# A change to a kernel

A Trainium2 kernel in Tile. Each change is traced through the code before it is run; then its result is given, and at the end why.

## The inputs

From the reference program:

~~~python
D_MODEL = 1024
BATCH = 1
SEQ = 2048
DEPTH = 1
N_META = 16
BLOCK = 128
PAD = BLOCK - N_META
HEAD_DIM = 64
SB_HEADS = 8
SB_WIDTH = SB_HEADS * HEAD_DIM
SWA_Q_HEADS = 16
SWA_KV_HEADS = 2
SWA_GROUP = SWA_Q_HEADS // SWA_KV_HEADS
SWA_WIDTH = SWA_Q_HEADS * HEAD_DIM
SWA_KV_WIDTH = SWA_KV_HEADS * HEAD_DIM
WINDOW = 128
ROPE_THETA = 10000.0
RMS_EPS = 1e-6
SPLITS = (SB_WIDTH, SB_WIDTH, SB_WIDTH, SWA_WIDTH, SWA_KV_WIDTH, SWA_KV_WIDTH, SB_WIDTH, SWA_WIDTH, D_MODEL, D_MODEL)
IN_COLS = sum(SPLITS)
kernel_name = "hybrid_stickbreak_swa_sink_gated"
_drawn_inputs = setup_inputs
def setup_inputs(seed: int = 0) -> dict:
    key = jax.random.key(seed)
    ks = jax.random.split(key, 10)
    f32 = jnp.float32
    x = jax.random.normal(ks[0], (BATCH, SEQ, D_MODEL), f32)
    meta_tokens = jax.random.normal(ks[1], (N_META, D_MODEL), f32)
    norm_gain = 1.0 + 0.02 * jax.random.normal(ks[2], (DEPTH, D_MODEL), f32)
    w_in = jax.random.normal(ks[3], (DEPTH, D_MODEL, IN_COLS), f32) * D_MODEL ** -0.5
    w_branch_sb = jax.random.normal(ks[4], (DEPTH, SB_WIDTH, D_MODEL), f32) * SB_WIDTH ** -0.5
    w_branch_swa = jax.random.normal(ks[5], (DEPTH, SWA_WIDTH, D_MODEL), f32) * SWA_WIDTH ** -0.5
    w_out = jax.random.normal(ks[6], (DEPTH, D_MODEL, D_MODEL), f32) * D_MODEL ** -0.5
    attn_sinks = jax.random.normal(ks[7], (DEPTH, SWA_Q_HEADS), f32)
    final_norm_gain = 1.0 + 0.02 * jax.random.normal(ks[8], (D_MODEL,), f32)
    return {"x": x, "meta_tokens": meta_tokens, "norm_gain": norm_gain, "w_in": w_in,
            "w_branch_sb": w_branch_sb, "w_branch_swa": w_branch_swa, "w_out": w_out,
            "attn_sinks": attn_sinks, "final_norm_gain": final_norm_gain}
def setup_inputs(seed=0):
    import zlib
    import numpy as np
    out = dict(_drawn_inputs(seed))
    spreads = {}
    factors = {'meta_tokens': 4.942, 'norm_gain': 8.0, 'attn_sinks': 8.0, 'final_norm_gain': 3.0}
    for name, (base, spread) in spreads.items():
        noise = np.random.default_rng([zlib.crc32(name.encode()), seed]).standard_normal(out[name].shape)
        drawn = base * np.exp(spread * noise) if base else spread * noise
        out[name] = __import__('jax').numpy.asarray(drawn.astype(out[name].dtype))
    for name, factor in factors.items():
        out[name] = (out[name] * factor).astype(out[name].dtype)
    return out
~~~

## The kernel

This version passes the check below. Parts that the changes do not touch are left out, as marked.

~~~python
from contextlib import ExitStack
import concourse.bass as bass
import concourse.tile as tile
from concourse import mybir
from concourse._compat import with_exitstack
F32 = mybir.dt.float32
F32R = mybir.dt.float32r
I32 = mybir.dt.int32
BF16 = mybir.dt.bfloat16
AF = mybir.ActivationFunctionType
ALU = mybir.AluOpType
AX = mybir.AxisListType
PSUM = bass.MemoryType.PSUM
DRAM = bass.MemoryType.DRAM
P = 128
D = 1024
KT = D // P
SEQ = 2048
NM = 16
GT = 512
RW = GT + NM
NB = SEQ // P
EPS = 1e-6
LT = 5
REST = ((11, 14), (16, 18))
PLAIN = 18
XS = 4
QB = 4
MID = 3
XP = (3, 7)
HS = True
SR = (1.05, 1.09)
ULAG = 3
AB = 6
QW = 6.0
C_SBQ, C_SBK, C_SBV, C_SWQ, C_SWK, C_SWV, C_SBZ, C_SWZ, C_GSB, C_GSW = (
    0, 512, 1024, 1536, 2560, 2688, 2816, 3328, 4352, 5376)
def f32(ap):
    return ap.bitcast(F32)
@with_exitstack
def tile_kernel(ctx, tc, x, xt, meta, metat, gain, w_in, w_sb, w_sw, w_out, sinks, fgain,
                cost, sint, ident_c, sel_c, out):
    nc = tc.nc
    V, A, G, T = nc.vector, nc.scalar, nc.gpsimd, nc.tensor
    def DMA(dst, src):
        nc.sync.dma_start(*(t.bitcast(F32) if t.dtype == F32R else t for t in (dst, src)))
    ctx.enter_context(tc.manual_schedule(engines={mybir.EngineType.PE}))
    cp = ctx.enter_context(tc.tile_pool(name="const", bufs=1, side="left"))
    dp = ctx.enter_context(tc.tile_pool(name="dram", bufs=1, space=DRAM))
    pp = ctx.enter_context(tc.tile_pool(name="ps", bufs=1, space=PSUM))
    def ps(tag):
        return pp.tile([P, 512], F32, tag=tag, name="ps_" + tag, bufs={"g": 2, "z": 2, "zm": 1, "t": 2, "o": 1}[tag])
    A.preload_act_table_set("natural_log_exp_and_others")
    ident = cp.tile([P, P], F32, name="ident")
    gn = cp.tile([P, KT], F32, name="gn")
    sel = cp.tile([P, 2, P], I32, name="sel")
    skb = cp.tile([P, 16], F32, name="skb")
    def late_consts():
        for i in range(2):
            DMA(sel[:, i, :], sel_c)
        DMA(skb, sinks.to_broadcast([P, 16]))
    vm = cp.tile([P, 4, P], F32R, name="vm")
    wm = [cp.tile([P, GT], F32R, name=f"wm{i}") for i in range(2)]
    vn = cp.tile([P, 4], F32, name="vn")
    vf = cp.tile([P, 16], F32, name="vf")
    mx = cp.tile([P, KT, 48], F32R, name="mx")
    mcs = cp.tile([P, 40], F32, name="mcs")
    for t in (vm, mx):
        V.memset(f32(t), 0.0)
    def dram(name, shape, dt=F32):
        return dp.tile(shape, dt, tag=name, name=name)
# ... lines 72 to 84 left out
    def split(h, l, src):
        if hsplit[0]:
            A.copy(h, src)
        else:
            G.tensor_scalar(h, src, 1.0, 1.0, op0=ALU.mult, op1=ALU.mult)
        (V if vsplit[0] else G).tensor_tensor(l, src, f32(h), op=ALU.subtract)
    def evac_split(h, l, acc, scale=1.0):
        A.activation(h, acc, AF.Copy, scale=scale)
        V.scalar_tensor_tensor(l, acc, scale, f32(h), op0=ALU.mult, op1=ALU.subtract)
    def rsqrt(r, ssq, pool, mid=lambda: None, t=None):
        V.tensor_scalar(ssq, ssq, 1.0 / D, EPS, op0=ALU.mult, op1=ALU.add)
        A.activation(r, ssq, AF.Ln)
        A.activation(r, r, AF.Exp, scale=-0.5)
        mid()
        if t is None:
            t = pool.tile([P, 4], F32, tag="nwt", name="nwt", bufs=2)[:r.shape[0], :r.shape[1]]
        V.tensor_tensor(t, r, r, op=ALU.mult)
        V.tensor_tensor(t, t, ssq, op=ALU.mult)
        V.tensor_scalar(t, t, -0.5, 1.5, op0=ALU.mult, op1=ALU.add)
        V.tensor_tensor(r, r, t, op=ALU.mult)
# ... lines 105 to 119 left out
    def chain(*gens):
        for g in gens:
            yield from g
    def drain(*gens):
        for _ in chain(*gens):
            pass
    wp = ctx.enter_context(tc.tile_pool(name="w", bufs=1, side="right"))
    kept = {}
    put_off, ready = [], {}
    def load(c0, w=w_in):
        raw = wp.tile([P, KT, P], F32, tag="raw", name="raw", bufs=2)[:, :w.shape[2], :]
        DMA(raw, w[c0 // P])
        return raw
    def weights(c0, w=w_in, raw=None, split=split):
# ... lines 134 to 136 left out
        wh, wl = (wp.tile([P, KT, P], F32R, tag=t, name=t, bufs=3)[:, :n, :] for t in ("wh", "wl"))
# ... lines 138 to 142 left out
        raw = load(c0, w) if raw is None else raw
# ... lines 144 to 152 left out
    def rings():
        lp = cst.enter_context(tc.tile_pool(name="cl", bufs=1, side="left"))
        return lambda dt=F32R: lp.tile([P, GT], dt, tag="L", name="ringl", bufs=32)
# ... lines 156 to 172 left out
    def finish(ringl, osw, first):
        cp = cst.enter_context(tc.tile_pool(name="wb", bufs=1, side="right"))
        banks = iter(range(1 << 30))
        def bank():
            return ps("gzt"[next(banks) % 3])
        def ringr(n, dt=F32R):
            return cp.tile([P, GT], dt, tag=f"R{n}", name="ringr", bufs=16)
        def small(tag, bufs):
            return cp.tile([P, GT], F32, tag=tag, name=tag, bufs=bufs)
        fg = cp.tile([P, D], F32, name="fg")
        DMA(fg, fgain.to_broadcast([P, D]))
        small("gt", 3), ringr(0), ringr(1)
        cp.tile([P, 48], F32, name="padr")
        def project(acc, ws, ox):
            nk = len(ox)
            for k in range(nk):
                (wh, wl), (h, l) = ws, ox[k]
                T.matmul(acc, lhsT=wh[:, k, :], rhs=h, start=k == 0, stop=False)
                T.matmul(acc, lhsT=wh[:, k, :], rhs=l, start=False, stop=False)
                T.matmul(acc, lhsT=wl[:, k, :], rhs=h, start=False, stop=k == nk - 1)
        for half, groups in enumerate(halves):
            part, merged, wo = {}, {}, {}
            def out_weights(k, ch):
                raw = small("a", AB)
                DMA(raw, w_out[0, k * P:(k + 1) * P, ch * GT:(ch + 1) * GT])
                h, l = wo[k, ch] = ringr(ch), ringr(ch)
                A.copy(h, raw)
                V.tensor_tensor(l, raw, f32(h), op=ALU.subtract)
# ... lines 201 to 228 left out
            for g in groups:
                for ts_ in ((0, 1, 2), (3,)) if g == groups[0] else ((0, 1), (2, 3)):
                    res, ssq = {}, {}
                    end = (half, g, ts_[-1]) == (1, groups[1], 3)
                    for ch in range(2):
                        cs = slice(ch * GT, (ch + 1) * GT)
                        for t in ts_:
                            row = g * GT + t * P
                            if ch == 0:
                                res[t] = cp.tile([P, D], F32, tag="xr", name="res", bufs=3)
# ... lines 239 to 248 left out
                            sq = cp.tile([P, GT], mybir.dt.bfloat16, tag="a", name="sq", bufs=AB)
                            if ch == 0:
                                ssq[t] = cp.tile([P, 2], F32, tag="ssq", name="ssq2", bufs=4)
# ... lines 252 to 255 left out
                            if end and t == 3:
                                V.tensor_tensor(r, r, fg[:, cs], op=ALU.mult)
                                if ch == 0:
                                    s0 = cp.tile([P, 1], F32, tag="rs", name="rs2", bufs=4)
                                    V.tensor_scalar(s0, ssq[t][:, 0:1], 1.0 / D, EPS, op0=ALU.mult, op1=ALU.add)
                    for t in ts_:
                        row = g * GT + t * P
                        if end and t == 3:
                            s1 = ssq[t][:, 1:2]
                            rs, u = (cp.tile([P, 1], F32, tag="rs", name="rs2", bufs=4) for _ in range(2))
# ... lines 266 to 278 left out
                        rs = cp.tile([P, 1], F32, tag="rs", name="rs2", bufs=4)
# ... lines 280 to 289 left out
    xp = fst.enter_context(tc.tile_pool(name="x", bufs=1, side="right"))
    tp = fst.enter_context(tc.tile_pool(name="tmp", bufs=1, side="right"))
    xh, xl = {}, {}
    def tmp(dt=F32, rows=P):
        return tp.tile([rows, GT], dt, tag="tmp", name="tmp", bufs=7)
    def ring_x(dt=F32):
        return tp.tile([P, GT], dt, tag="xs", name="xs", bufs=XS)
    def sums():
        return tp.tile([P, 2, 4], F32, tag="ssq", name="ssq", bufs=3)
    def squares(src, rows, n):
        ssq = sums()
        for i in range(n):
            for f in range(2):
                t = ring_x()
                DMA(t[:rows], src[i * rows:(i + 1) * rows, f * GT:(f + 1) * GT])
                A.activation(t[:rows], t[:rows], AF.Square, accum_out=ssq[:rows, f, i:i + 1])
        return ssq
    def scales(ssq, rows, n, tag="rs", mid=lambda: None):
        V.tensor_tensor(ssq[:rows, 0, :n], ssq[:rows, 0, :n], ssq[:rows, 1, :n], op=ALU.add)
        rs = tp.tile([P, 4], F32, tag=tag, name="rs", bufs=2)
        rsqrt(rs[:rows, :n], ssq[:rows, 0, :n], tp, mid)
        return rs
    def spread(rs, rows, n):
        acc = ps("t")
        for i in range(n):
            T.transpose(acc[:, i * rows:(i + 1) * rows], rs[:rows, i:i + 1].to_broadcast([rows, P]), ident[:rows, :rows])
        return acc[:, :n * rows]
    def scale_rows(rs, rb=None):
        if rb is None:
            rb = tp.tile([P, GT], F32, tag="rb", name="rb", bufs=1)
        A.copy(rb, spread(rs, P, 4))
        return rb
    def x_tiles(key, n):
        xh[key] = xp.tile([P, KT, GT], F32R, tag=f"xh{n}", name="xh")
        xl[key] = xp.tile([P, KT, GT], F32R, tag=f"xl{n}", name="xl")
    def normal(g, k, t, rb):
        V.scalar_tensor_tensor(t, t, gn[:, k:k + 1], rb, op0=ALU.mult, op1=ALU.mult)
        A.copy(xh[g][:, k, :], t)
        yield
        V.tensor_tensor(xl[g][:, k, :], t, f32(xh[g][:, k, :]), op=ALU.subtract)
    def prep(g, rs, rb=None):
        x_tiles(g, g % 2)
        if rb is None:
            rb = scale_rows(rs)
        for k in range(KT):
            t = ring_x()
            DMA(t, xt[g, k])
            drain(normal(g, k, t, rb))
    def prep_meta(rs):
        t = ring_x()[:, :KT * NM].rearrange("p (k t) -> p k t", k=KT)
        DMA(t, metat.rearrange("(k p) t -> p k t", p=P))
        rows = spread(rs, NM, 1)
        V.tensor_tensor(t, t, gn.unsqueeze(2).to_broadcast([P, KT, NM]), op=ALU.mult)
        V.tensor_tensor(t, t, rows.unsqueeze(1).to_broadcast([P, KT, NM]), op=ALU.mult)
        yield
        A.copy(mx[:, :, 0:NM], t)
        V.tensor_tensor(mx[:, :, 32:], t, f32(mx[:, :, 0:NM]), op=ALU.subtract)
    def gemm(acc, w, g, pm=None):
        wh, wl = w
        for k in range(KT):
            T.matmul(acc, lhsT=wh[:, k, :], rhs=xh[g][:, k, :], start=k == 0, stop=False)
            T.matmul(acc, lhsT=wh[:, k, :], rhs=xl[g][:, k, :], start=False, stop=False)
            T.matmul(acc, lhsT=wl[:, k, :], rhs=xh[g][:, k, :], start=False, stop=k == KT - 1)
            if k < KT - 1 or pm is not None:
                yield 0.65
        if pm is not None:
            gemm_meta(pm, w)
    def gemm_meta(pm, w):
        for k in range(KT):
            for t in w:
                T.matmul(pm[:48, :P], lhsT=mx[:, k, :], rhs=t[:, k, :], start=k == 0 and t is w[0],
                         stop=k == KT - 1 and t is w[1])
    def meta_sum(pm):
        t = tp.tile([NM, P], F32, tag="ms", name="ms", bufs=2)
        A.copy(t, pm[32:48, :P])
        V.tensor_tensor(t, pm[0:NM, :P], t, op=ALU.add)
        return t
    def meta_cols(ms, bank="zm"):
        tr = ps(bank)
        T.transpose(tr[:, :NM], ms, ident[:NM, :NM])
        return tr[:, :NM]
    def col_tile(w, g, use, first=False, bank="g", mbank="zm"):
        acc = ps(bank)
        pm = ps(mbank) if first else None
        yield from gemm(acc, w, g, pm)
        use(g, acc, None if pm is None else meta_sum(pm))
        yield 0.65
    spare = [False]
    held_ms = {}
    def load_held():
        for p in range(2):
            held_ms[p] = tp.tile([NM, P], F32, tag="msh", name="msh", bufs=2)
            DMA(held_ms[p], msd[p])
        pending.extend(held)
    def low(acc):
        return acc.bitcast(F32R) if spare[0] else tmp(F32R)
    def sb_k(p):
        def use(g, acc, ms):
            h, l = tmp(F32R), low(acc)
            evac_split(h, l, acc)
            for i, t in enumerate((h, l)):
                DMA(kd[p][g][i][:, :GT], t)
            if ms is not None:
                def later():
                    mc = meta_cols(held_ms[p] if p < 2 else ms, "t" if p < 2 else "zm")
                    h, l = tmp(F32R)[:, :NM], tmp(F32R)[:, :NM]
                    A.copy(h, mc)
                    V.tensor_tensor(l, mc, f32(h), op=ALU.subtract)
                    for i, t in enumerate((h, l)):
                        DMA(kd[p][3][i][:, GT:], t)
                pending.append(later)
        return weights(C_SBK + p * P), use, True
    def sb_q(p):
        def use(g, acc, ms):
            h, l = tmp(F32R), low(acc)
            evac_split(h, l, acc, 0.125)
            DMA(qd[p][g][0], h)
            DMA(qd[p][g][1], l)
        return weights(C_SBQ + p * P), use, False
    def to_rows(acc, hv, lv):
        t = tmp()
        A.copy(t, acc)
        def later():
            tr = ps("zm")
            for i in range(4):
                T.transpose(tr[:, i * P:(i + 1) * P], t[:, i * P:(i + 1) * P], ident)
            evac_split(hv, lv, tr.rearrange("p (b a d) -> p b a d", b=4, a=2))
        return later
    def meta_rows(ms, hv, lv):
        mv = ms.rearrange("p (a d) -> p a d", a=2)
        A.copy(hv, mv)
        V.tensor_tensor(lv, mv, f32(hv), op=ALU.subtract)
    pending, soon, late = [], [], []
    def flush(queue):
        todo = queue[:]
        del queue[:]
        for f in todo:
            f()
    def flush_all():
        while soon or late or pending:
            for queue in (soon, late, pending):
                flush(queue)
    def sb_v(p):
        def use(g, acc, ms):
            t, d = tmp(), tmp()
            A.copy(t, acc)
            V.tensor_tensor(d[:, :GT - 1], t[:, 1:], acc[:, :GT - 1], op=ALU.subtract)
            f0 = p % 2 * 8
            A.copy(vf[:, f0 + g % 2 * 4:f0 + g % 2 * 4 + 4], t.rearrange("p (b q) -> p b q", b=4)[:, :, 0])
            def join(nxt):
                V.tensor_tensor(d[:, GT - 1:], nxt, t[:, GT - 1:], op=ALU.subtract)
                if g % 2 == 0:
                    A.copy(vn[:, p:p + 1], t[:, 0:1])
            def rows():
                tr = ps("zm")
                for i in range(4):
                    T.transpose(tr[:, i * P:(i + 1) * P], d[:, i * P:(i + 1) * P], ident)
                if g < 2:
                    vt = wp.tile([P, 4, 2, P], F32R, tag="raw", name="vt", bufs=2)
                else:
                    vt = tp.tile([P, 4, 2, P], F32R, tag="vt", name="vt", bufs=1)
                evac_split(vt[:, :, :, 0:64], vt[:, :, :, 64:128], tr.rearrange("p (b a d) -> p b a d", b=4, a=2))
                DMA(vd[p][g].rearrange("a p b d -> p b a d"), vt)
            def firsts():
                tr = ps("t")
                T.transpose(tr[:8, :P], vf[:, f0:f0 + 8], ident)
                vb = tmp(F32R)
                for i, t in enumerate((vb[:8, :P], vb[:8, P:2 * P])):
                    if i == 0:
                        A.copy(t, tr[:8, :P])
                    else:
                        V.tensor_tensor(t, tr[:8, :P], f32(vb[:8, :P]), op=ALU.subtract)
                    DMA(vm[96 + 8 * i:104 + 8 * i, p], t)
            def meta():
                mc = meta_cols(ms)
                m = tmp()
                mv, md = m[:, :NM + 1], m[:, 32:64]
                G.memset(m[:, NM:64], 0.0)
                A.copy(mv[:, :NM], mc)
                for a in range(2):
                    r = slice(64 * a, 64 * a + 64)
                    V.tensor_tensor(md[r, NM * a:NM * (a + 1)], mv[r, 1:], mv[r, :NM], op=ALU.subtract)
                join(mv[:, 0:1])
                def turned():
                    tr = ps("t")
                    T.transpose(tr[:32, :P], md, ident)
                    A.copy(vm[0:32, p], tr[:32, :P])
                    V.tensor_tensor(vm[64:96, p], tr[:32, :P], f32(vm[0:32, p]), op=ALU.subtract)
                    A.copy(vm[32:64, p], f32(vm[0:32, p]))
                    rows()
                soon.append(turned)
            if ms is None:
                join(vn[:, p:p + 1] if g % 2 else vf[:, f0 + 4:f0 + 5])
            pending.append(rows if ms is None else meta)
            if g % 2 == 0:
                pending.append(lambda: late.append(firsts))
        return weights(C_SBV + p * P), use, "back"
    def gate(c0, dst, silu):
        def use(g, acc, ms):
            e = tmp()
            A.activation(e, acc, AF.Sigmoid)
            if silu:
                V.tensor_tensor(e, acc, e, op=ALU.mult)
            DMA(dst[g], e)
        return weights(c0), use, False
    def sums_of_x(bp, groups):
        g, g2 = groups
        b = {"11": (g, 0), "12": (g2, 0), "21": (g, KT // 2), "22": (g2, KT // 2)}
        q = {n: [t[i][:, k:k + KT // 2, :] for t in (xh, xl)] for n, (i, k) in b.items()}
        for t in ("s4h", "s4l"):
            bp.tile([P, KT // 2, P], F32R, tag=t, name=t, bufs=2)
        for n in ("t4", "t1", "t3", "t2"):
            q[n] = [bp.tile([P, KT // 2, GT], F32R, tag=n + e, name=n + e) for e in "hl"]
        def whole(n, k):
            t = tmp()
            V.tensor_tensor(t, f32(q[n][0][:, k, :]), f32(q[n][1][:, k, :]), op=ALU.add)
            return t
        def parted(n, k, t):
            h, l = (u[:, k, :] for u in q[n])
            A.copy(h, t)
            V.tensor_tensor(l, t, f32(h), op=ALU.subtract)
        ks = range(KT // 2)
        held = [], []
        for k in ks:
            b11, b12, b22 = (whole(n, k) for n in ("11", "12", "22"))
            t3, t1 = ring_x(), ps(("t", "t", "o", "zm")[k])
            V.tensor_tensor(t3, b22, b12, op=ALU.subtract)
            V.tensor_tensor(b22, t3, b11, op=ALU.add)
            parted("t2", k, b22)
            V.tensor_tensor(t1, b12, b11, op=ALU.subtract)
            held[0].append(t1)
            held[1].append(t3)
        yield q
        for n, ts in zip(("t1", "t3"), held):
            for k in ks:
                parted(n, k, ts[k])
        for k in ks:
            b21, (t2h, t2l) = whole("21", k), (f32(t[:, k, :]) for t in q["t2"])
            V.tensor_tensor(b21, b21, t2h, op=ALU.subtract)
            V.tensor_tensor(b21, b21, t2l, op=ALU.subtract)
            parted("t4", k, b21)
        yield q
    def pair_weights(bp, ca, cb, plain, first):
        t1, t3, t2 = ([wp.tile([P, KT, P], F32R, tag=t, name=t, bufs=3) for t in ("wh", "wl")] for _ in range(3))
        t4 = [bp.tile([P, KT // 2, P], F32R, tag=t, name=t, bufs=2) for t in ("s4h", "s4l")]
        lo, hi = slice(0, KT // 2), slice(KT // 2, KT)
        key = w_in.name, ca, cb
        if key in kept:
            for ts, ks in zip((t1, t3, t2, t4), kept[key]):
                for t, k in zip(ts, ks):
                    DMA(t, k)
        else:
            a, b = load(ca), load(cb)
            s = tp.tile([P, KT, P], F32, tag="vt", name="s", bufs=1)
            def parts(hl, t):
                A.copy(hl[0], t)
                V.tensor_tensor(hl[1], t, f32(hl[0]), op=ALU.subtract)
            parts(t1, a)
            V.tensor_tensor(s[:, hi], a[:, lo], b[:, lo], op=ALU.subtract)
            V.tensor_tensor(s[:, lo], b[:, hi], s[:, hi], op=ALU.subtract)
            parts(t3, s)
            V.tensor_tensor(a[:, lo], a[:, lo], s[:, lo], op=ALU.add)
            V.tensor_tensor(a[:, hi], a[:, hi], s[:, lo], op=ALU.subtract)
            parts(t2, a)
            parts(t4, b[:, hi])
            if plain:
                t5 = [(ring_x if first else tmp)(F32R).rearrange("p (k c) -> p k c", k=KT // 2) for _ in range(2)]
                parts(t5, b[:, lo])
                for c in (ca, cb):
                    kept[w_in.name, c] = [dram(f"{e}_{w_in.name}_{c}", [P, KT, P], F32R) for e in "hl"]
                for k, t in zip(kept[w_in.name, ca], t1):
                    DMA(k, t)
                for k, t, u in zip(kept[w_in.name, cb], t5, t4):
                    DMA(k[:, lo], t)
                    DMA(k[:, hi], u)
            else:
                kept[key] = []
                for n, ts in enumerate((t1, t3, t2, t4)):
                    kept[key].append([dram(f"p{n}{e}_{ca}", list(t.shape), F32R) for e, t in zip("hl", ts)])
                    for k, t in zip(kept[key][n], ts):
                        DMA(k, t)
        w = {"22": t4}
        for (n, n2), t in ((("11", "12"), t1), (("s2", "s3"), t3), (("s1", "s4"), t2)):
            w[n], w[n2] = ([u[:, c] for u in t] for c in (lo, hi))
        return w
    def seven(w, b, tag, use, lead):
        def product(acc, n, m, first, last):
            (wh, wl), (bh, bl) = w[n], b[m]
            for k in range(KT // 2):
                for i, (l, r) in enumerate(((wh, bh), (wh, bl), (wl, bh))):
                    T.matmul(acc, lhsT=l[:, k, :], rhs=r[:, k, :], start=first and k == i == 0,
                             stop=k == KT // 2 - 1 and i == 2, skip_group_check=not (first and last))
        a0, p1 = ps("g"), tmp()
        product(a0, "11", "11", True, lead)
        A.copy(p1, a0)
        if lead:
            a3 = ps(tag)
            product(a3, "12", "21", True, True)
            t = tmp()
            V.tensor_tensor(t, a3, p1, op=ALU.add)
            use(0, 0, t)
        yield
        a1, a2 = ps("z"), ps("t")
        u2, u3 = tmp(), tmp()
        product(a1, "s2", "t2", True, False)
        V.tensor_tensor(u2, a1, p1, op=ALU.add)
        if not lead:
            product(a0, "12", "21", False, True)
            use(0, 0, a0)
        a3 = ps(tag)
        product(a2, "s1", "t1", True, False)
        product(a1, "s3", "t3", False, True)
        V.tensor_tensor(u3, a1, p1, op=ALU.add)
        product(a3, "22", "t4", True, True)
        V.tensor_tensor(p1, a2, u3, op=ALU.add)
        V.tensor_tensor(u3, a3, u3, op=ALU.add)
        use(1, 1, p1)
        use(1, 0, u3)
        yield
        product(a2, "s4", "22", False, True)
        V.tensor_tensor(u2, a2, u2, op=ALU.add)
        use(0, 1, u2)
    def gate_pair(bp, ga, gb, groups, q, tag, plain, lead):
        tiles = ga, gb
        def use(m, n, t):
            c0, dst, silu, src = tiles[m]
            e = tmp()
            A.activation(e, t, AF.Sigmoid)
            if silu:
                V.tensor_tensor(e, t, e, op=ALU.mult)
            o = ring_x()
            DMA(o, src[groups[n]])
            V.tensor_tensor(e, e, o, op=ALU.mult)
            DMA(dst[groups[n]], e)
        w = pair_weights(bp, ga[0], gb[0], plain, lead)
        yield
        yield from seven(w, q, tag, use, lead)
    def in_line(pairs):
        for n, g in enumerate(pairs):
            if n == 0:
                next(g)
                yield n
                next(g)
            next(g)
            if n + 1 < len(pairs):
                next(pairs[n + 1])
                next(pairs[n + 1])
            drain(g)
            yield n
    def tiles_by_tile(makes, groups, meta=False):
        for mk in makes:
            w, use, wants = mk()
            for n, g in enumerate(reversed(groups) if wants == "back" else groups):
                yield from lagged(col_tile(w, g, use, meta and wants and n == 0))
    def by_group(ts, groups):
        for g in groups:
            for w, use, _ in ts:
                yield from lagged(col_tile(w, g, use))
    def lagged(gen):
        for n, c in enumerate(gen):
            yield c
            if n in (2, 4, 6):
                flush({2: soon, 4: late, 6: pending}[n])
    waiting = []
    def then(f):
        if hold[0]:
            waiting.append(f)
        else:
            f()
    hold = [False]
    def window(half, groups, sp):
        kk = sp.tile([P, 4, 9 * P], F32R, name="kk")
        vv = sp.tile([P, 9, 2, P], F32R, name="vv")
        ct = sp.tile([P, 2 * GT], F32, name="ct")
        sn = sp.tile([P, 2 * GT], F32, name="sn")
        DMA(ct, cost[:, groups[0] * GT:(groups[0] + 2) * GT])
        DMA(sn, sint[:, groups[0] * GT:(groups[0] + 2) * GT])
        sp.tile([P, 2, GT], F32R, tag="q", name="q", bufs=QB)
        for t in ("ph", "pl", "ch", "cl"):
            sp.tile([P, 4, P], F32R, tag=t, name=t, bufs=1)
        sp.tile([P, 2, GT], F32, tag="os", name="os", bufs=1)
        if half == 0:
            cm, sm = mcs[:, 0:NM], mcs[:, NM:2 * NM]
            DMA(cm, cost[:, SEQ:])
# ... lines 674 to 679 left out
        def rope(acc, c, s, t, u, scale):
            for o in range(0, P, 64):
                A.activation(u[o:o + 32], acc[o + 32:o + 64], AF.Copy, scale=scale)
                A.activation(u[o + 32:o + 64], acc[o:o + 32], AF.Copy, scale=scale)
            V.scalar_tensor_tensor(t, acc, scale, c, op0=ALU.mult, op1=ALU.mult)
            V.tensor_tensor(u, u, s, op=ALU.mult)
            V.tensor_tensor(t, t, u, op=ALU.add)
        def put_k(t, c0, n):
            cs = slice(c0, c0 + n)
            for a in range(2):
                r = slice(64 * a, 64 * a + 64)
                o = slice(64 - 64 * a, 128 - 64 * a)
                for d in (r, o):
                    A.copy(kk[d, 2 * a, cs], t[r])
                for d in (r, o):
                    V.tensor_tensor(kk[d, 2 * a + 1, cs], t[r], f32(kk[r, 2 * a, cs]), op=ALU.subtract)
        def cols(n):
            return slice(n * GT, (n + 1) * GT)
        def sw_k():
            def use(g, acc, ms):
                n = g - groups[0]
                t = tmp()
                rope(acc, ct[:, cols(n)], sn[:, cols(n)], t, tmp(), 1.0)
                then(lambda: put_k(t, n * GT, GT))
                if ms is not None:
                    def later():
                        t, u = (tmp()[:, :NM] for _ in range(2))
                        rope(meta_cols(ms, "t"), cm, sm, t, u, 1.0)
                        put_k(t, 8 * P, NM)
                    pending.append(later)
            return weights(C_SWK), use, True
        def sw_v():
            def use(g, acc, ms):
                n = g - groups[0]
                rows = to_rows(acc, vv[:, 4 * n:4 * n + 4, :, 0:64], vv[:, 4 * n:4 * n + 4, :, 64:128])
                def later():
                    rows()
                    if ms is not None:
                        meta_rows(ms, vv[:NM, 8, :, 0:64], vv[:NM, 8, :, 64:128])
                    if half == 0 and n == 0:
                        DMA(ksv, kk[:, :, 0:P])
                        DMA(vsv, vv[:, 0].rearrange("p a d -> p (a d)"))
                pending.append(later)
            return weights(C_SWV), use, True
        qs = {}
        def sw_q(p):
            def use(g, acc, ms):
                n = g - groups[0]
                t = tmp()
                rope(acc, ct[:, cols(n)], sn[:, cols(n)], t, tmp(), 0.125)
                q = sp.tile([P, 2, GT], F32R, tag="q", name="q", bufs=QB)
                def put_q():
                    for a in range(2):
                        r = slice(64 * a, 64 * a + 64)
                        o = slice(64 - 64 * a, 128 - 64 * a)
                        A.copy(q[r, a, :], t[r])
                        V.tensor_tensor(q[o, a, :], t[r], f32(q[r, a, :]), op=ALU.subtract)
                then(put_q)
                qs[p, g] = q, clock[0] + QW
            return weights(C_SWQ + p * P), use, False
        def scores(s, g, i, st):
            kv = s // 2
            blk = 4 * (g - groups[0]) + i
            sc = sp.tile([P, 4, P + 1], F32, tag="sc", name="sc", bufs=4)
# ... lines 744 to 758 left out
            nm, den = (sp.tile([P, 4], F32, tag=t, name=t, bufs=2) for t in ("nm", "den"))
# ... lines 760 to 766 left out
        def differences(b):
            w = tmp().rearrange("p (b a d) -> p b a d", b=2, a=2)
            V.tensor_tensor(w, f32(vv[:, b:b + 2]), f32(vv[:, b + 1:b + 3]), op=ALU.subtract)
            t = tmp()[:, :2 * P].rearrange("p (b a d) -> p b a d", b=2, a=2)
            V.tensor_tensor(t, w[:, :, :, 0:64], w[:, :, :, 64:], op=ALU.add)
            d = ring_x(F32R).rearrange("p (b a d) -> p b a d", b=2, a=2)
            A.copy(d[:, :, :, 0:64], t)
            V.tensor_tensor(d[:, :, :, 64:], t, f32(d[:, :, :, 0:64]), op=ALU.subtract)
            dv.extend([d[:, 0], d[:, 1]])
        def turn(s, g, i, st):
            tr = ps("t")
            for hh in range(4):
                T.transpose(tr[:, hh * P:(hh + 1) * P], st["sc"][:, hh, :P], ident)
            ph, pl, ch, cl = (sp.tile([P, 4, P], F32R, tag=t, name=t, bufs=1) for t in ("ph", "pl", "ch", "cl"))
            evac_split(ph, pl, tr.rearrange("p (a k) -> p a k", a=4))
            for full, cur in ((ph, ch), (pl, cl)):
                G.affine_select(out=cur, in_=f32(full), pattern=[[0, 4], [-1, P]],
                                compare_op=ALU.is_ge, fill=0.0, base=0, channel_multiplier=1)
            st["p"] = (ph, pl, ch, cl)
        def values(s, g, i, st):
            kv = s // 2
            blk = 4 * (g - groups[0]) + i
            if i == 0:
                os_[0] = sp.tile([P, 2, GT], F32, tag="os", name="os", bufs=1)
# ... lines 791 to 807 left out
        def attend():
            units = [(s, g, i, {}) for s in range(4) for g in groups for i in range(4)]
            n = len(units)
            for u in range(n + ULAG):
                if u >= ULAG:
                    turn(*units[u - ULAG])
                yield 1.25
                if u < n:
                    last = 2 * units[u][0] + 1, units[u][1]
                    while last not in qs or (clock[0] < qs[last][1] and not ending):
                        yield 0
                    scores(*units[u])
                    if u < 4:
                        differences(2 * u)
                    yield 0.9
                if u >= ULAG:
                    values(*units[u - ULAG])
        return sw_k, sw_v, sw_q, attend, ending
    def stick(groups, bp, squared=()):
        kt, vc = {}, {}
        rows_of = {}
        mask, xq = [], []
        bp.tile([P, 4, P], F32R, tag="v", name="vc", bufs=5)
        for t, name, n in (("q1", "q1", 2), ("q2", "q2", 2), ("wh", "wth", 3), ("wl", "wtl", 3)):
            bp.tile([P, GT], F32R, tag=t, name=name, bufs=n)
# ... lines 833 to 839 left out
        def load_kv(h, g):
            p, a = divmod(h, 2)
            r = slice(64 * a, 64 * a + 64)
            if h not in kt:
                if h == 1:
                    bp.tile([P, 40], F32, name="pad")
                kt[h] = bp.tile([P, (4 - groups[0]) * GT + NM], F32R, tag=f"k{h % 2}", name="kt", bufs=1)
            for c in range(g, 4):
                if (h, c) in vc:
                    continue
                c0 = (c - groups[0]) * GT
                cs = slice(c0, c0 + GT + (NM if c == 3 else 0))
                DMA(kt[h][0:64, cs], kd[p][c][0][r])
                DMA(kt[h][64:128, cs], kd[p][c][1][r])
                v = vc[h, c] = bp.tile([P, 4, P], F32R, tag="v", name="vc", bufs=5)
                DMA(v, vd[p][c][a])
        def load_q(h, g):
            p, a = divmod(h, 2)
            r = slice(64 * a, 64 * a + 64)
            q1 = bp.tile([P, GT], F32R, tag="q1", name="q1", bufs=2)
            q2 = bp.tile([P, GT], F32R, tag="q2", name="q2", bufs=2)
            for t in range(2):
                DMA(q1[64 * t:64 * t + 64], qd[p][g][t][r])
                DMA(q2[64 * t:64 * t + 64], qd[p][g][1 - t][r])
            return q1, q2
        state = {}
        pairs = {}
        def pair(h, g):
            if (h // 2, g) not in pairs:
                pairs[h // 2, g] = ring_x()[:, :P].rearrange("p (j a m) -> p j a m", j=4, a=2), ring_x()
            return pairs[h // 2, g]
        def row(h, g, n, j):
            if n == j == 0:
                load_kv(h, g)
                state[h, g] = {"q": load_q(h, g), "last": {}}
                n1 = len(state) - 1
                for t, acc in xq:
                    A.activation(t, t, AF.Square, accum_out=acc)
                del xq[:]
                if n1 > 5:
                    for src, acc in squared[2 * n1 - 12:2 * n1 - 10]:
                        t = bp.tile([P, GT], F32, tag="xq", name="xq", bufs=4)
                        DMA(t, src)
                        xq.append((t, acc))
            st = state[h, g]
            last = st["last"]
            b0 = 4 * (g + n) + j
            nb = min(4, NB - b0)
            end = b0 + nb == NB
            w = nb * P + (NM if end and nb < 4 else 0)
            k0 = (b0 - 4 * groups[0]) * P
            own = end and nb == 4
            z = ps("z")
            zm = ps("zm") if own else None
            parts = [(z, 0, w // 2), (zm, w // 2, w + NM)] if own else [(z, 0, w)]
            w = parts[-1][2]
            for t, qt in enumerate(st["q"]):
                lq = qt[:, j * P:(j + 1) * P]
                for acc, a, b in parts:
                    T.matmul(acc[:, :b - a], lhsT=lq, rhs=kt[h][:, k0 + a:k0 + b], start=t == 0, stop=t == 1)
            r = bp.tile([P, RW], F32, tag="row", name="row", bufs=12)
            for acc, a, b in parts:
                A.activation(r[:, a:b], acc[:, :b - a], AF.Sigmoid, scale=-1.0)
            if not mask:
                mask.append(bp.tile([P, RW], BF16, name="mask"))
                G.memset(mask[0], 0.0)
                G.affine_select(out=mask[0][:, :P], in_=mask[0][:, :P], pattern=[[1, P]], compare_op=ALU.is_ge,
                                fill=1.0, base=-1, channel_multiplier=-1)
            if n == 0:
                V.tensor_tensor_scan(r[:, :w], r[:, :w], mask[0][:, :w], 1.0, op0=ALU.mult, op1=ALU.max)
            else:
                V.tensor_tensor_scan(r[:, :w], r[:, :w], r[:, :w], last[j], op0=ALU.mult, op1=ALU.min)
            last[j] = r[:, w - 1:w]
            rows_of[h, g, n, j] = r
            if end:
                G.tensor_copy(pair(h, g)[0][:, j, h % 2], r[:, w - NM:w])
        def turn(h, g, n, i):
            i = 3 - i if n == 0 else i
            nr = i + 1 if n == 0 else 4
            tr = ps("t")
            for j in range(nr):
                k0 = (i - j) % 4 * P
                T.transpose(tr[:, j * P:(j + 1) * P], rows_of[h, g, n - (j > i), j][:, k0:k0 + P], ident)
            m = nr * P
            wh = bp.tile([P, GT], F32R, tag="wh", name="wth", bufs=3)
            wl = bp.tile([P, GT], F32R, tag="wl", name="wtl", bufs=3)
            evac_split(wh[:, :m], wl[:, :m], tr[:, :m])
            av_todo.append((h, g, vc[h, g + n][:, i, :], wh[:, :m], wl[:, :m], n == 0 and i == 3, i == (0 if g == 3 else 3) and g + n == 3))
        def turn_meta(h, g):
            tr = ps("t")
            for j in range(4):
                T.transpose(tr[:32, j * P:(j + 1) * P], pair(h, g)[0][:, j].rearrange("p a m -> p (a m)"), ident)
            w = wm[g % 2]
            evac_split(w[0:32], w[32:64], tr[:32])
            A.copy(w[64:96], f32(w[0:32]))
            av_todo.append((h, g, vm[:, h // 2, :], w, None, False, False))
        def values():
            h, g, v, wh, wl, first, last = av_todo.pop(0)
            st = state[h, g]
            if first:
                st["o"] = ps("o")
            o = st["o"]
# ... lines 942 to 948 left out
            for r in (wh, wl):
                T.matmul(o[:, :n], lhsT=v, rhs=r, start=first and r is wh, stop=last and r is wl)
            if last:
                p, a = divmod(h, 2)
                t, both = tmp(), pair(h, g)[1]
# ... lines 954 to 959 left out
        steps = [(h, g, n, j) for h in range(8) for g in reversed(groups) for n in range(4 - g) for j in range(4)]
        n = len(steps)
        turned = []
        for s in range(n + LT + 3):
            if s < n:
                row(*steps[s])
                yield 0.45 if s > LT else 1.0
            t = s - LT
            if 0 <= t < n:
# ... lines 969 to 980 left out
    plain = ([(C_GSB + p * P, gs[p], False, None) for p in range(8)] + [(C_GSW + p * P, gw[p], False, None) for p in range(8)])
# ... lines 982 to 987 left out
    hand.enter_context(tc.manual_schedule(engines={mybir.EngineType.DVE}))
    with (tc.tile_pool(name="start", bufs=1, side="left") as bp,
# ... lines 990 to 992 left out
        def unscaled(g, k, t):
            DMA(t, xt[g, k])
            uh, ul = xh["u", g][:, k, :], xl["u", g][:, k, :]
            A.activation(uh, t, AF.Copy, scale=gn[:, k:k + 1])
            V.scalar_tensor_tensor(ul, t, gn[:, k:k + 1], f32(uh), op0=ALU.mult, op1=ALU.subtract)
        def wide(g, i):
            t = bp.tile([P, D], F32, tag="row0", name="row0", bufs=3)
            DMA(t, x[g * GT + i * P:g * GT + (i + 1) * P, :])
            return t
        def square(t, ssq, i, f=0):
            A.activation(t, t, AF.Square, accum_out=ssq[:, f, i:i + 1])
        def products(g, n, tag):
            accs[g, n] = ps(tag)
            drain(gemm(accs[g, n], ts[n][0], ("u", g)))
        def meta_product(n):
            pm = ps("zm")
            gemm_meta(pm, ts[n][0])
            ms[n] = meta_sum(pm)
        def scaled(g, n, rb):
            t = tmp()
            V.tensor_tensor(t, accs[g, n], rb, op=ALU.mult)
            return t
        def in_turns(*gens):
            live = list(gens)
            while live:
                live = [i for i in live if next(i, i) is not i]
# ... lines 1019 to 1022 left out
        def by_halves(wh, wl, raw):
            a, b = slice(0, KT // 2), slice(KT // 2, KT)
            A.copy(wh[:, a], raw[:, a])
            V.tensor_tensor(wl[:, a], raw[:, a], f32(wh[:, a]), op=ALU.subtract)
            def rest():
                A.copy(wh[:, b], raw[:, b])
                G.tensor_tensor(wl[:, b], raw[:, b], f32(wh[:, b]), op=ALU.subtract)
            second.append(rest)
        raw = load(C_SBK)
# ... lines 1032 to 1035 left out
        for k in range(KT):
            raws.append(bp.tile([P, GT], F32, tag="raw0", name="raw0", bufs=KT))
# ... lines 1038 to 1048 left out
        def blocks(g):
            r = slice(g * GT + 3 * P, (g + 1) * GT)
            ts = [(wide(g, i), i, 0) for i in range(3)] + [(ring_x(), 3, f) for f in range(2)]
            for t, i, f in ts[3:]:
                DMA(t, x[r, f * GT:(f + 1) * GT])
            return ts
# ... lines 1055 to 1059 left out
        xh["u", g1] = bp.tile([P, KT, GT], F32R, tag="uh", name="uh")
        xl["u", g1] = bp.tile([P, KT, GT], F32R, tag="ul", name="ul")
        for k in range(KT):
            unscaled(g1, k, bp.tile([P, GT], F32, tag="raw1", name="raw1", bufs=4) if k < 4 else tmp())
        rb0 = scale_rows(rs, bp.tile([P, GT], F32, tag="rb0", name="rb0"))
# ... lines 1065 to 1074 left out
        def last_weights(n):
            c = (C_SWK, C_SWV)[n]
            ready[c] = weights(c, raw=raw2[n])
# ... lines 1078 to 1099 left out
        raw = load(C_SWQ)
        pair = wp.tile([P, KT, P], F32, tag="raw", name="raw", bufs=2).rearrange("p k c -> p (k c)")
# ... lines 1102 to 1124 left out
    put_off = None
    held = pending[:]
    del pending[:]
    for half, groups in enumerate(halves):
        gts = gts_of[half]
        with tc.tile_pool(name=f"swa{half}", bufs=1, side="left") as sp:
            m = half == 0
            vsplit[0] = True
            if not m:
                ts = [mk() for mk in sbt[:3]]
                rs = rs1
            if not m:
                prep(groups[1], rs)
                A.activation(tp.tile([P, 4], F32, tag="nwt", name="nwt", bufs=2)[:, :1], xl[groups[1]][:, 0, 0:1], AF.Exp, scale=0.0)
                drain(by_group(ts, groups[:1]), by_group(ts, groups[1:]))
            if m:
                late_consts()
            sw_k, sw_v, sw_q, attend, ending = window(half, groups, sp)
            q = [[lambda p=p: sw_q(p) for p in (2 * s, 2 * s + 1)] for s in range(4)]
            steps = [(s, g) for s in range(4) for g in groups]
            if m:
# ... lines 1146 to 1158 left out
                late.extend(meta_k)
                pending.append(load_held)
            else:
                drain(tiles_by_tile([sw_k, sw_v], groups), tiles_by_tile(q[0], groups[:1]))
# ... lines 1163 to 1165 left out
            side = attend()
            weave(main, side, 4 * 2.15 / 20.8 * SR[half])
            ending.append(1)
            drain(side)
            flush_all()
        with tc.tile_pool(name=f"sb{half}", bufs=1, side="left") as bp:
            hsplit[0] = vsplit[0] = True
            next_sums = {g: sums() for g in halves[1]} if half == 0 else {}
            side = stick(groups, bp, [(x[g * GT + i * P:g * GT + (i + 1) * P, f * GT:(f + 1) * GT], ssq[:, f, i:i + 1])
                                      for g, ssq in next_sums.items() for i in range(4) for f in range(2)])
            ahead = 3 - half
            drain(tiles_by_tile(gts[1:ahead], groups))
            rest, pairs0 = REST[half]
            cost_sb = 8 * sum(4 * (4 - g) for g in groups) * 1.31 + 8 * 0.75
            ratio = cost_sb / ((rest - ahead) * 10.4)
            weave(tiles_by_tile(gts[ahead:rest], groups), side, ratio)
            drain(side)
        with tc.tile_pool(name=f"pairs{half}", bufs=1, side="left") as bp:
            ts = [mk() for mk in gts[rest:pairs0]]
            sums_q = sums_of_x(bp, groups)
            tq = next(sums_q)
            for n, (w, use, _) in enumerate(ts):
                for i, g in enumerate(groups):
                    drain(lagged(col_tile(w, g, use, bank="gz"[i])))
            order = gss[half]
            todo = in_line([gate_pair(bp, order[n], order[n + 1], groups, tq, ("o", "zm")[n // 2 % 2],
                                      half == 0 and n < PLAIN, n == pairs0) for n in range(pairs0, 26, 2)])
            next(todo)
            next(sums_q)
            for n in todo:
                if half == 0 and n == 4:
# ... lines 1197 to 1199 left out
                    rs = tp.tile([P, 8], F32, tag="rs8", name="rs", bufs=1)
                    rsqrt(rs, t, tp, t=u)
                    rs0, rs1 = rs[:, :4], rs[:, 4:]
        if half == 0:
            rb = scale_rows(rs0)
            ts = [mk() for mk in gts[26:]]
# ... lines 1206 to 1208 left out
        else:
# ... lines 1210 to 1212 left out
            for mk in gts[26:]:
                if mk is gts[-1]:
                    with tc.manual_schedule(engines={mybir.EngineType.Activation}):
                        drain(tiles_by_tile([mk], groups))
                        A.preload_act_table_set("natural_log_exp_and_others")
# ... lines 1218 to 1221 left out
            osw.update(gated(zw, None, todo, ringl, tmp))
    first = weights(0, w_sw)
    fst.close()
    finish(ringl, osw, first)
    cst.close()
_OUT = (2048, 1024)
def kernel(**inputs):
    import numpy as np
    import concourse.bacc as bacc
    from concourse.bass_utils import run_bass_kernel_spmd
    a = {k: np.asarray(v) for k, v in inputs.items()}
    half = 32
    inv = np.power(10000.0, (-np.arange(half, dtype=np.float32) / np.float32(half)).astype(np.float64)).astype(np.float32)
    pos = np.arange(SEQ + NM - 1, -1, -1, dtype=np.float32)
    ang = (pos[None, :] * inv[:, None]).astype(np.float64)
    sin = np.sin(ang).astype(np.float32)
    q = np.arange(P)
    def col_tiles(w):
        return w.reshape(w.shape[0] // P, P, w.shape[1] // P, P).transpose(2, 1, 0, 3)
    arrays = {
# ... lines 1242 to 1252 left out
        "cost": np.tile(np.cos(ang).astype(np.float32), (4, 1)),
        "sint": np.tile(np.concatenate([-sin, sin]), (2, 1)),
# ... lines 1255 to 1259 left out
    args = [nc.dram_tensor(f"in_{k}", v.shape, mybir.dt.from_np(v.dtype), kind="ExternalInput").ap()
            for k, v in arrays.items()]
    args.append(nc.dram_tensor("out_0", _OUT, F32, kind="ExternalOutput").ap())
# ... lines 1263 to 1267 left out
~~~

## The check

Each version is built for the chip and then run in the instruction-level simulator with its race detector on. The run must end, and the outputs must be finite and agree with the reference within bounds. A version can fail by a data race, a semaphore race, a deadlock, NaN or inf, wrong values, a read of memory that it has not written, or a refusal by the build. The simulator fills memory that was never written with NaN and refuses most reads of bytes that still belong to an earlier tile. Tile gives a tile its slot at its first write; tiles of one tag take their slots in the order in which the code first writes them, while other ready work may be reordered; a deadlock over slots is found when the kernel is built. The race detector takes semaphore waits and drains, with what follows from them, as order. Queue order serves between TensorE's matmuls and transposes, except in the row-tile case below; on another engine it does not order a compute instruction's write after an earlier compute instruction's read, whatever the distance. It also counts as data races, when nothing orders them, two engines on one PSUM bank and 32-partition quadrant, reads included; two matmuls from different row tiles of one tiling mode into one bank and quadrant; and two Pool instructions in which different Q7 cores both read or both write the same 16 partitions, the cores being counted from each operand's start partition. A wait on an engine's compute instruction covers its earlier compute instructions. Most reads of SBUF or PSUM bytes last written under another tensor's name are refused, padding included.

## Change 1, to the kernel above

~~~diff
--- before.py
+++ after.py
@@ -527,14 +527,18 @@
             b21, (t2h, t2l) = whole("21", k), (f32(t[:, k, :]) for t in q["t2"])
             V.tensor_tensor(b21, b21, t2h, op=ALU.subtract)
             V.tensor_tensor(b21, b21, t2l, op=ALU.subtract)
-            parted("t4", k, b21)
+            held[0].append(b21)
         yield q
-    def pair_weights(bp, ca, cb, plain, first):
+        for k, t in zip(ks, held[0][KT // 2:]):
+            parted("t4", k, t)
+        yield q
+    def pair_weights(bp, ca, cb, plain):
         t1, t3, t2 = ([wp.tile([P, KT, P], F32R, tag=t, name=t, bufs=3) for t in ("wh", "wl")] for _ in range(3))
         t4 = [bp.tile([P, KT // 2, P], F32R, tag=t, name=t, bufs=2) for t in ("s4h", "s4l")]
         lo, hi = slice(0, KT // 2), slice(KT // 2, KT)
         key = w_in.name, ca, cb
         if key in kept:
+            yield
             for ts, ks in zip((t1, t3, t2, t4), kept[key]):
                 for t, k in zip(ts, ks):
                     DMA(t, k)
@@ -548,12 +552,13 @@
             V.tensor_tensor(s[:, hi], a[:, lo], b[:, lo], op=ALU.subtract)
             V.tensor_tensor(s[:, lo], b[:, hi], s[:, hi], op=ALU.subtract)
             parts(t3, s)
+            yield
             V.tensor_tensor(a[:, lo], a[:, lo], s[:, lo], op=ALU.add)
             V.tensor_tensor(a[:, hi], a[:, hi], s[:, lo], op=ALU.subtract)
             parts(t2, a)
             parts(t4, b[:, hi])
             if plain:
-                t5 = [(ring_x if first else tmp)(F32R).rearrange("p (k c) -> p k c", k=KT // 2) for _ in range(2)]
+                t5 = [ring_x(F32R).rearrange("p (k c) -> p k c", k=KT // 2) for _ in range(2)]
                 parts(t5, b[:, lo])
                 for c in (ca, cb):
                     kept[w_in.name, c] = [dram(f"{e}_{w_in.name}_{c}", [P, KT, P], F32R) for e in "hl"]
@@ -572,7 +577,7 @@
         for (n, n2), t in ((("11", "12"), t1), (("s2", "s3"), t3), (("s1", "s4"), t2)):
             w[n], w[n2] = ([u[:, c] for u in t] for c in (lo, hi))
         return w
-    def seven(w, b, tag, use, lead):
+    def seven(w, b, tag, use, lead, between):
         def product(acc, n, m, first, last):
             (wh, wl), (bh, bl) = w[n], b[m]
             for k in range(KT // 2):
@@ -587,13 +592,16 @@
             product(a3, "12", "21", True, True)
             t = tmp()
             V.tensor_tensor(t, a3, p1, op=ALU.add)
-            use(0, 0, t)
         yield
         a1, a2 = ps("z"), ps("t")
         u2, u3 = tmp(), tmp()
         product(a1, "s2", "t2", True, False)
         V.tensor_tensor(u2, a1, p1, op=ALU.add)
-        if not lead:
+        if lead:
+            between()
+            use(0, 0, t)
+            yield
+        else:
             product(a0, "12", "21", False, True)
             use(0, 0, a0)
         a3 = ps(tag)
@@ -609,7 +617,7 @@
         product(a2, "s4", "22", False, True)
         V.tensor_tensor(u2, a2, u2, op=ALU.add)
         use(0, 1, u2)
-    def gate_pair(bp, ga, gb, groups, q, tag, plain, lead):
+    def gate_pair(bp, ga, gb, groups, q, tag, plain, lead, between):
         tiles = ga, gb
         def use(m, n, t):
             c0, dst, silu, src = tiles[m]
@@ -621,16 +629,24 @@
             DMA(o, src[groups[n]])
             V.tensor_tensor(e, e, o, op=ALU.mult)
             DMA(dst[groups[n]], e)
-        w = pair_weights(bp, ga[0], gb[0], plain, lead)
+        w = yield from pair_weights(bp, ga[0], gb[0], plain)
         yield
-        yield from seven(w, q, tag, use, lead)
+        yield from seven(w, q, tag, use, lead, between)
     def in_line(pairs):
         for n, g in enumerate(pairs):
             if n == 0:
                 next(g)
+                next(g)
                 yield n
+                with tc.manual_schedule(engines={mybir.EngineType.DVE}):
+                    next(g)
+                    next(g)
+                    next(pairs[1])
+                    next(g)
+            else:
                 next(g)
-            next(g)
+                if n + 1 < len(pairs):
+                    next(pairs[n + 1])
             if n + 1 < len(pairs):
                 next(pairs[n + 1])
                 next(pairs[n + 1])
@@ -868,17 +884,19 @@
             if (h // 2, g) not in pairs:
                 pairs[h // 2, g] = ring_x()[:, :P].rearrange("p (j a m) -> p j a m", j=4, a=2), ring_x()
             return pairs[h // 2, g]
+        def row_tile():
+            return bp.tile([P, RW], F32, tag="row", name="row", bufs=15 if squared else 12)
         def row(h, g, n, j):
             if n == j == 0:
+                state[h, g] = {"q": load_q(h, g), "last": {}}
                 load_kv(h, g)
-                state[h, g] = {"q": load_q(h, g), "last": {}}
                 n1 = len(state) - 1
                 for t, acc in xq:
                     A.activation(t, t, AF.Square, accum_out=acc)
                 del xq[:]
                 if n1 > 5:
                     for src, acc in squared[2 * n1 - 12:2 * n1 - 10]:
-                        t = bp.tile([P, GT], F32, tag="xq", name="xq", bufs=4)
+                        t = row_tile()[:, :GT]
                         DMA(t, src)
                         xq.append((t, acc))
             st = state[h, g]
@@ -897,7 +915,7 @@
                 lq = qt[:, j * P:(j + 1) * P]
                 for acc, a, b in parts:
                     T.matmul(acc[:, :b - a], lhsT=lq, rhs=kt[h][:, k0 + a:k0 + b], start=t == 0, stop=t == 1)
-            r = bp.tile([P, RW], F32, tag="row", name="row", bufs=12)
+            r = row_tile()
             for acc, a, b in parts:
                 A.activation(r[:, a:b], acc[:, :b - a], AF.Sigmoid, scale=-1.0)
             if not mask:
@@ -1189,7 +1207,7 @@
                     drain(lagged(col_tile(w, g, use, bank="gz"[i])))
             order = gss[half]
             todo = in_line([gate_pair(bp, order[n], order[n + 1], groups, tq, ("o", "zm")[n // 2 % 2],
-                                      half == 0 and n < PLAIN, n == pairs0) for n in range(pairs0, 26, 2)])
+                                      half == 0 and n < PLAIN, n == pairs0, lambda: next(sums_q)) for n in range(pairs0, 26, 2)])
             next(todo)
             next(sums_q)
             for n in todo:
~~~

### Trace

1. The diff, hunk by hunk.
 - `sums_of_x`: the four `b21` tiles (tag `tmp`, 7 slots) go into `held[0]`; `parted("t4", ...)` moves behind a second `yield q`, and a third yield follows.
 - `pair_weights`: becomes a generator with one yield on each branch; `first` is dropped; `t5` always comes from `ring_x` (tag `xs`, `XS = 4`).
 - `seven`: the lead calls `between()`, then `use(0, 0, t)`, then yields once more.
 - `gate_pair`: takes `between` and uses `yield from`.
 - `in_line`: new step order, with a DVE manual section for n = 0.
 - `row`: `load_q` now precedes `load_kv`; the `xq` tiles take tag `row`, with 15 slots if `squared`, else 12.
 - Call site: passes `lambda: next(sums_q)`.

2. Do the generators step evenly? A lead pair yields in `pair_weights` (Y0), in `gate_pair` (Y1), after `a3` (Y2), after `use(0, 0, t)` (Y3) and after `use(1, 0, u3)` (Y4). A later pair lacks Y3.
 - n = 0: two `next(g)` reach Y1, then the outer yield. Inside the section come Y2, Y3, Y0 of pair 1, and Y4. The shared lines bring pair 1 to Y1 and Y2, then `drain(g)`.
 - n = 1: `next(g)` takes pair 1 to Y4, pair 2 gets Y0, then Y1 and Y2.
 - Last: `next(g)` gives Y4, both guards are false, and drain ends it.
 No step meets StopIteration. No generator yields out of the `with` block. `return w` reaches `w = yield from ...` on both branches.

3. Does `sums_q` have enough yields, and are the indices right? First next: t2 parted, t1 and t3 held. Second: t1 and t3 parted, four `b21` appended. Third, from `between`: `held[0][KT // 2:]` is entries 4..7, zipped with k = 0..3. The loop that parts t1 and t3 uses `ts[k]` for k below 4 and runs before the appends, so it never sees `b21`. The third next ends on the final yield. The lambda looks up `sums_q` when called; in each half that is the current generator.

4. Is `q["t4"]` read before it is written? Its reader is `product(a3, "22", "t4", True, True)`, after Y3 in the lead. `between()` is called before Y3. Pair 1 reads it only after that. The weights under `w["22"]` are written by `parts(t4, b[:, hi])` or the kept loads, before Y1. Every read has an earlier writer under the same name.

5. Do seven `tmp` slots suffice? First writes in order: b21 ×4, p1 (5), t (6), u2 (7). `u3` is named early but gets its slot only at its first write, after Y3. Next comes `between()`: `A.copy(h, t)` and the subtract for four k, each the last reader of a `b21`. Then `e` in `use(0, 0, t)` is the eighth and takes the slot of b21[0]. DVE order in the section is t, u2, four t4 subtracts, then the `e` products, so nothing needed to free a `b21` sits behind a write that needs its slot. The fit is exact: one more long-held `tmp` would stall u2. Earlier gate tiles free `e` after their DMA, and their `use` appends nothing to `pending`. `t5` of pair 1, which was `tmp` before, is now `xs`. At Y4 the live ones are p1, u2, u3 and a few `e`, within 7.

6. Does the DVE order make a cycle with the weight slots? Tags `wh`/`wl` have 3 slots: t1, t3, t2 of the lead fill them. Y0 of pair 1 writes new t1 and t3 inside the section, ahead of `u3`.
 - New t1 takes the slot of lead t1, whose products "11" and "12" were issued in Y2.
 - New t3 needs lead t3, whose last reader is `product(a1, "s3", "t3", False, True)`, issued later, in Y4. The DVE therefore waits on TensorE here.
 What does TensorE need to get there? a2 from `t`, freed by t1 parting; a1 after u2 has read it; t1 and t3, parted earlier; the second a3 slot on `zm`, freed by the add into `t`. Each of those DVE instructions stands before the new t3 subtract. `u3`, `p1` and the rest come later and no TensorE step up to s3 needs them. The graph has an edge forward only; it is a wait, not a ring.

7. Do `raw`, `vt` and `s4h/s4l` survive the split at Y0? a, b and s stay live from Y0 to Y1. For the lead nothing is traced between. For pair 1 only Y4 of the lead is between, which writes tiles of `tmp`, `xs` and PSUM and none of `raw`, `vt` or `s4h/s4l`. Pair 2's Y0 follows pair 1's Y1, so the two `raw` slots and one `vt` slot pass on in order. On the kept branch the yield precedes the loads, so Y0 writes nothing. `s4h/s4l` has 2 slots for at most two pairs.

8. Ring `xs` with 4 slots: t3 of the sums ×4, then lead `t5` ×2, then `o`. The lead `t5` is traced ahead of the parting of t3, and its copies wait for slots. The parting depends on none of it: t3 sources and `bp` destinations are ready, and neither side is under the DVE section, which is entered later, so ready work may go ahead. Pair 1's `t5` follows the `o` of `use(1, 0, u3)`, whose product stands earlier in DVE order. Each `t5` leaves through its kept DMA. No ring.

9. PSUM: the TensorE sequence of the lead is a0 11, a3 12, a1 s2, a2 s1, a1 s3, a3 22, a2 s4. Moving `use` and `between` adds no matmul. u2 reads a1 between the products "s2" and "s3", whose matmuls set `skip_group_check`; the Trainium skill's PSUM page says that hardware allows a synchronised read of a partial sum, and Tile's tracking of `a1` supplies the wait. `between` touches no PSUM, since its sources are `tmp`.

10. Tag `row` in `stick`: is a deadlock possible with `xq` inside? Two tiles per unit, from n1 = 6 to 13, covering `squared[0:16]`; the last pair is squared at n1 = 14 of 16 units. At most 2 sit through a unit, leaving 13 slots for rows against 12 before. Their `Square` is traced at the next unit but needs only its DMA, and ACT is not hand-ordered there, so it may run early. Bytes: 4·2048 = 8192 go, 3·528·4 = 6336 come, so the pool shrinks. Reads stay inside `[:, :GT]`, which the DMA writes. In half 1 `squared` is an empty list, so 12 slots and no `xq`.

11. `load_q` before `load_kv`: tags q1, q2 against k0/k1, v. `state[h, g]` is set before `n1 = len(state) - 1`, as required. Both are complete before the matmuls of `row`, and Tile adds the waits.

12. New operand legality: `t5` as `ring_x(F32R)` is [128, 512], viewed as 4×128, the same bytes as `tmp`. The t4 parting on ACT and DVE reads SBUF and writes F32R in SBUF.

13. Weighing. No fault was found. The riskiest access is the write of `e` as the eighth `tmp` while four `b21` wait; it closes because `between()` precedes the activation into `e`. Second is the new t3 weight behind `s3`, closed by u2 standing before it in DVE order. Left-out lines (`weave`, `weights`, `gss`) are not judged. The forecast is that the version passes, with slot deadlock as the remaining risk.

Verdict before the run: it passes the check (chance of passing: 88 in 100).

### Result

The version passed the check. It also gave the right result on a Trainium2 chip.

## Why change 1 passed

A near version deadlocked:

~~~text
DeadlockException: Deadlock detected!
Tile raw_7770 (needed by I-7771, InstDMACopy from kernel.py::46) is waiting for a slot of tag 'raw' (without tag= or offset=, a tile's tag is its name) of pool 'w' (bufs=2); all of that tag's slots are held by raw_7551, raw_7553.
Tile wh_7547 (needed by I-7564, InstTensorCopy from kernel.py::548) is waiting for a slot of tag 'wh' (without tag= or offset=, a tile's tag is its name) of pool 'w' (bufs=3); all of that tag's slots are held by wh_7412, wh_7543, wh_7545.
If the tiles on a line above must be live at the same time, raise bufs= for their tag or give some of them another tag.
[cut]
~~~

From that version to this one:

~~~diff
--- before.py
+++ after.py
@@ -539,4 +539,5 @@
         key = w_in.name, ca, cb
         if key in kept:
+            yield
             for ts, ks in zip((t1, t3, t2, t4), kept[key]):
                 for t, k in zip(ts, ks):
@@ -552,4 +553,5 @@
             V.tensor_tensor(s[:, lo], b[:, hi], s[:, hi], op=ALU.subtract)
             parts(t3, s)
+            yield
             V.tensor_tensor(a[:, lo], a[:, lo], s[:, lo], op=ALU.add)
             V.tensor_tensor(a[:, hi], a[:, hi], s[:, lo], op=ALU.subtract)
@@ -628,5 +630,5 @@
             V.tensor_tensor(e, e, o, op=ALU.mult)
             DMA(dst[groups[n]], e)
-        w = pair_weights(bp, ga[0], gb[0], plain)
+        w = yield from pair_weights(bp, ga[0], gb[0], plain)
         yield
         yield from seven(w, q, tag, use, lead, between)
@@ -634,4 +636,5 @@
         for n, g in enumerate(pairs):
             if n == 0:
+                next(g)
                 next(g)
                 yield n
@@ -646,4 +649,5 @@
                     next(pairs[n + 1])
             if n + 1 < len(pairs):
+                next(pairs[n + 1])
                 next(pairs[n + 1])
             drain(g)
~~~

The tightest place is the DVE order inside `with tc.manual_schedule(engines={mybir.EngineType.DVE}):`. Tags `wh` and `wl` have three slots, filled by the lead's t1, t3 and t2. Pair 1's t2 can take the lead's t2 slot only after `product(a2, "s4", "22", False, True)`. That product accumulates into a2, so it must follow `V.tensor_tensor(p1, a2, u3, op=ALU.add)`.

The `yield` after `parts(t3, s)`, passed on by `w = yield from pair_weights(...)`, stops pair 1 inside the section after t1 and t3. Its t2 is traced by the `next(pairs[n + 1])` calls after the section, behind the lead's p1.

In the near version `w = pair_weights(...)` ran whole at `next(pairs[1])`. Pair 1's t2 subtract then stood ahead of the lead's u3 and p1 on DVE. It needs the t2 copy; the copy needs s4; s4 needs p1; p1 stands behind the subtract. The message shows `wh_7547` waiting behind `wh_7412`, `wh_7543` and `wh_7545`: likely pair 1's t2, with the lead's t2 and pair 1's t1 and t3 as holders. `raw_7770` likely waits in consequence, as pair 1's `a` and `b` stay live. The slot counts and the section come from the code; the deadlock and the two waits come from the message; the links through s4 and p1 are read from the code.

The trace in hindsight. One item in step 6 is false, without effect: TensorE does not need the second a3 slot to reach s3, since that a3 is first written by `product(a3, "22", "t4", True, True)`, which follows s3. Step 6 came nearest to deciding it: new t1 and t3 inside the section wait only on products up to s3, whose DVE needs stand earlier. It stopped short of the real danger, t2 waiting on s4, and step 7 examined the split only for `raw`, `vt` and `s4h/s4l`. Thus the line that protects the version was not named. Step 5's count recomputes: four `b21`, p1, t and u2 make seven, and `e` is the eighth. Step 10's 8192 and 6336 bytes recompute too. The result settles the doubts about slots of `tmp`, `xs` and `row` for this build. Steps 8 and 10 leaned partly on free reordering of other engines.

To carry over. When weight preparation for the next pair is moved into a section with fixed DVE order, check for each new tile whose last reader frees its slot, and whether that reader needs a DVE instruction placed later in the section.
